# A change to a kernel

A Trainium2 kernel in raw Bass. Each change is traced through the code before it is run; then its result is given, and at the end why.

## The inputs

From the reference program:

~~~python
D_MODEL = 1024
BATCH = 1
SEQ = 256
DEPTH = 2
CHUNK = 64
N_META = 16
D_MIX = D_MODEL
D_POOL = D_MIX // 4
D_CONV = D_MIX // 4
D_RET = D_MIX - D_POOL - D_CONV
POOL_WINDOWS = (2, 4, 8, 16)
N_POOL_GROUPS = len(POOL_WINDOWS)
POOL_GROUP = D_POOL // N_POOL_GROUPS
CONV_WIDTH = 31
RET_HEADS = 4
RET_HEAD_DIM = D_RET // RET_HEADS
ROPE_BASE = 10000.0
D_FF = ((8 * D_MODEL // 3 + 63) // 64) * 64
D_IN = D_POOL + 2 * D_CONV + 4 * D_RET
DEEPNORM_ALPHA = (2.0 * DEPTH) ** 0.25
DEEPNORM_BETA = (8.0 * DEPTH) ** -0.25
LN_EPS = 1e-5
HEAD_DIM = 64
Q_BLOCK = 128
EPS = 1e-6
NEG_INF = -1e30
A_HEADS = 8
A_PATTERNS = ((128, 1), (512, 4), (2048, 16))
B_HEADS = 4
B_DK = 64
B_DV = 128
B_GATE_RANK = 16
B_GATE_TAU = 16.0
B_CHUNK = 64
C_HEADS = 8
C_KV_HEADS = 2
C_WINDOW = 128
D_HEADS = 8
D_Q_RANK = 384
D_KV_RANK = 256
D_NOPE = 64
D_ROPE = 32
D_V = 64
D_FF_2 = -(-8 * D_MODEL // (3 * 256)) * 256
L0_IN = sum(L0_IN_SIZES)
L0_MIX = A_HEADS * HEAD_DIM + B_HEADS * B_DV
def setup_inputs(seed=0):
    out = dict(first_inputs(seed))
    for name, value in second_inputs(seed + 1).items():
        if name != "x":
            out[name + "_2"] = value
    return out
def setup_inputs(seed=0):
    import zlib
    import numpy as np
    out = dict(_drawn_inputs(seed))
    spreads = {}
    factors = {'conv_db': 3.476,
     'conv_ln_b': 6.91,
     'norm_ffn_post_2': 3.329,
     'gla_norm_2': 3.473,
     'mla_q_norm_2': 8.0,
     'mla_kv_norm_2': 7.509}
    for name, (base, spread) in spreads.items():
        noise = np.random.default_rng([zlib.crc32(name.encode()), seed]).standard_normal(out[name].shape)
        drawn = base * np.exp(spread * noise) if base else spread * noise
        out[name] = __import__('jax').numpy.asarray(drawn.astype(out[name].dtype))
    for name, factor in factors.items():
        out[name] = (out[name] * factor).astype(out[name].dtype)
    return out
~~~

## The kernel

This version passes the check below. Parts that the changes do not touch are left out, as marked.

~~~python
from contextlib import ExitStack
import numpy as np
import concourse.bass as bass
from concourse import mybir
F32 = mybir.dt.float32
F32R = mybir.dt.float32r
I32 = mybir.dt.int32
ALU = mybir.AluOpType
ACT = mybir.ActivationFunctionType
AX = mybir.AxisListType
P = 128
D = 1024
# ... lines 13 to 29 left out
SEEN_FROM = [max(0, 64 * ((lo - META) // 64) + META) for lo, _ in KTOK]
# ... lines 31 to 118 left out
def forward(nc, a):
    with ExitStack() as ctx:
# ... lines 121 to 123 left out
        S = SEQ
        def place(name, shape, dt=F32, offset=None):
            if offset is None:
# ... lines 127 to 147 left out
        ones = place("ones", [P, P])
# ... lines 149 to 237 left out
        both = placer(both_at)
# ... lines 239 to 280 left out
        ps = [ctx.enter_context(nc.psum_tensor(f"bank{i}", [P, 512], F32)) for i in range(8)]
# ... lines 282 to 316 left out
        mean_ready = sem("mean_ready")
        var_ready = sem("var_ready")
        mu_ready = sem("mu_ready")
# ... lines 320 to 465 left out
        ODD_UNITS = [(p, t, slice(h, h + 3 - p, 2 - p)) for p in range(2) for t in range(2)
# ... lines 467 to 469 left out
        def same_banks(u, start):
            v = u - 1 if u <= start else u - 2
            return v if v >= 0 and unit_banks(v, start)[0] is unit_banks(u, start)[0] else None
# ... lines 473 to 479 left out
        def _(sp):
# ... lines 481 to 518 left out
            def straight(chunks, raw_use=lambda i: 0, mixed=None):
                for i, (src, blocks) in enumerate(chunks):
# ... lines 521 to 523 left out
                    if mixed is not None and i == CONV_AT:
# ... lines 525 to 545 left out
        def _(pool):
# ... lines 547 to 628 left out
                    add_tiles(squared, sq, S)
        @block.tensor
        def _(pe):
            seen, st, first = Seen(), Stream(), First()
            def mm3(out, w, x, first, last):
                pe.matmul(out, w[0], x[0], start=first, stop=False)
                pe.matmul(out, w[0], x[1], start=False, stop=False)
                return pe.matmul(out, w[1], x[0], start=False, stop=last)
            def wpair(slot, b, n=1):
                return w_hi[:, slot, b * P:(b + n) * P], w_lo[:, slot, b * P:(b + n) * P]
            def hpair(k, lo=0, n=T):
                return hs(h_hi, k, lo, n), hs(h_lo, k, lo, n)
            def gpair(k, n):
                return g_hi[:, k, first.lo:n], g_lo[:, k, first.lo:n]
            def chunk_is_split(ahead, pairs=0):
                return st.value(ahead, pairs, 3)
            def output_sum(n, summed, scaled):
                if scaled:
                    pe.wait_ge(eps_row, 1)
                    pe.matmul(ps[7][:, 0:n], ones[:], var_e[:], start=True, stop=False)
                pe.wait_ge(acc_ready, seen.next(acc_ready))
                pe.matmul(ps[7][:, 0:n], ones[:], acc[:, 0:n], start=not scaled, stop=False)
                seen.skip(y_ready, KD)
                for m in range(summed, KD - 1):
                    pe.wait_ge(squared, seen.at(squared, m + 1))
                    pe.matmul(ps[7][:, 0:n], ones[:], sq[:, m, 0:n], start=False, stop=False)
                pe.wait_ge(squared, seen.next(squared, KD))
                pe.matmul(ps[7][:, 0:n], ones[:], sq[:, KD - 1, 0:n], start=False, stop=True).then_inc(var_ready, 1)
            def shift():
                pe.wait_ge(y0_ready, seen.at(y0_ready, 1))
                pe.matmul(ps[6][:, first.lo:T], ones[:], y[:, 0, first.lo:], start=True, stop=True).then_inc(m0_ready, 1)
            def residual_sums():
                pe.wait_ge(acc_ready, seen.next(acc_ready))
                pe.matmul(ps[6][:, first.lo:T], ones[:], acc[:, first.lo:], start=True, stop=True).then_inc(mean_ready, 1)
                pe.wait_ge(acc2_ready, seen.next(acc2_ready))
                pe.matmul(ps[7][:, first.lo:T], ones[:], acc2[:, first.lo:], start=True, stop=True).then_inc(var_ready, 1)
                seen.skip(squared, KD)
            def last_residual_sums(left=1):
                lo = first.lo
                pe.wait_ge(acc_ready, seen.next(acc_ready))
                pe.matmul(ps[6][:, lo:T], ones[:], acc[:, lo:], start=True, stop=False)
                pe.wait_ge(y_ready, seen.at(y_ready, 0))
                for m in range(KD - left, KD):
                    last = pe.matmul(ps[6][:, lo:T], ones[:], y[:, m, lo:], start=False, stop=m == KD - 1)
                last.then_inc(mean_ready, 1)
                pe.wait_ge(acc2_ready, seen.next(acc2_ready))
                pe.matmul(ps[7][:, lo:T], ones[:], acc2[:, lo:], start=True, stop=False)
                for m in range(KD - left, KD):
                    pe.wait_ge(squared, seen.at(squared, m + 1))
                    last = pe.matmul(ps[7][:, lo:T], ones[:], sqb[:, m % 2, lo:], start=False, stop=m == KD - 1)
                last.then_inc(var_ready, 1)
                seen.skip(squared, KD)
            def upair(k):
                return us(u_hi, k, first.lo, U - first.lo), us(u_lo, k, first.lo, U - first.lo)
            def first_chunk(tiles, banks, n, slot, half=False):
                for k in range(KD):
                    if half and k == KD // 2:
                        pe.wait_ge(w_ready, chunk_is_split(0))
                    pe.wait_ge(h_ready, seen.next(h_ready))
                    lasts = [mm3(bank[:, first.lo:n], wpair(slot, k * tiles + e), hpair(k, first.lo, n - first.lo),
                                 k == 0, k == KD - 1)
                             for e, bank in zip(range(tiles), banks)]
                return lasts
            def shifted_tile(bank, slot, tiles, e, leads, left=0):
                if leads:
                    seen.skip(u_hi_done, KD)
                for k in range(KD):
                    if leads and k == KD - 2:
                        if left:
                            last_residual_sums(left)
                        else:
                            residual_sums()
                    if leads:
                        pe.wait_ge(u_ready, seen.next(u_ready))
                    last = mm3(bank[:, first.lo:U], wpair(slot, k * tiles + e), upair(k), k == 0, k == KD - 1)
                return last
            def sums_are_read():
                pe.wait_ge(var_done, seen.next(var_done))
            def second_sum():
                pe.wait_ge(acc_ready, seen.next(acc_ready))
# ... lines 709 to 714 stand in the diff
                else:
                    pe.wait_ge(w_ready, chunk_is_split(1))
                weights = (wpair(st.wslot(0), 0, UP_BLOCKS), (wx_hi, wx_lo))
                for k in range(KD):
                    if halved and k == KD // 2:
                        pe.wait_ge(w_ready, chunk_is_split(1))
                    x_hi, x_lo = hpair(k, 0, S)
                    pe.wait_ge(u_hi_done, seen.next(u_hi_done))
                    for c, (hi, lo) in enumerate(weights):
                        for e in range(2):
                            b = (2 * k + e) * P
                            pe.matmul(ps[2 * c + e][:, 0:S], hi[:, b:b + P], x_hi, start=k == 0, stop=False)
                            pe.matmul(ps[2 * c + e][:, 0:S], lo[:, b:b + P], x_hi, start=False, stop=False)
                    pe.wait_ge(u_ready, seen.next(u_ready))
                    for c, (hi, lo) in enumerate(weights):
                        for e in range(2):
                            b = (2 * k + e) * P
                            last = pe.matmul(ps[2 * c + e][:, 0:S], hi[:, b:b + P], x_lo, start=False, stop=k == KD - 1)
                        if k == KD - 1:
                            last.then_inc(chunk_used, 1)
                st.flip ^= 1
            def down_by_token():
                for c in range(TOK_CHUNKS):
                    pe.wait_ge(w_ready, chunk_is_split(c))
                    if TOK_UNITS * c < FT:
                        pe.wait_ge(g_ready, seen.at(g_ready, min(FT, TOK_UNITS * (c + 1))))
                    for t in range(2):
                        tok = slice(t * P, (t + 1) * P)
                        for i in range(TOK_UNITS):
                            half, k = divmod(c * TOK_UNITS + i, FT)
                            cols = slice(i * TOK_COLS, (i + 1) * TOK_COLS)
                            last = mm3(ps[4 + 2 * half + t][:, 0:TOK_COLS], (g_hi[:, k, tok], g_lo[:, k, tok]),
                                       (w_hi[:, st.wslot(c), cols], w_lo[:, st.wslot(c), cols]), k == 0, k == FT - 1)
                            if k == FT - 1:
                                last.then_inc(half_done, 1)
                    if c + 1 < TOK_CHUNKS:
                        last.then_inc(chunk_used, 1)
                    if c == 6:
                        pe.wait_ge(eps_row, 2)
                        for t in range(2):
                            last = pe.matmul(ps[0][:, t:t + 1], var_e[:, t * P:(t + 1) * P], ones[:, 0:1],
                                             start=True, stop=True)
                        last.then_inc(tok_mm, 1)
                    elif c == 7:
                        pe.wait_ge(x_ready, 2)
                        pe.wait_ge(eps_col, 1)
                        for b in range(4):
                            t, half = divmod(b, 2)
                            for n in range(4):
                                last = pe.transpose(ps[b][:, n * P:(n + 1) * P],
                                                    h[:, 4 * half + n, META + t * P:META + (t + 1) * P], ident[:])
                            last.then_inc(out_t, 1)
            def ffn_s(by_token=False):
                first_pair(2 if by_token else 1)
                def up(i, j, c=None):
                    pe.wait_ge(w_ready, chunk_is_split(j, i))
                    b = 2 * c if c in (2, 3) else 2 * j
                    if c == 3:
                        pe.wait_ge(sum_in, seen.next(sum_in))
                    elif c in (4, 5):
                        pe.wait_ge(up_free, seen.at(up_free, c - 1))
                    elif c is None:
                        pe.wait_ge(up_free, seen.at(up_free, i * 2 + (j + 1)))
                    for e in range(2):
                        for k in range(KD):
                            last = mm3(ps[b + e][:, 0:S], wpair(st.wslot(j), 2 * k + e), hpair(k, 0, S),
                                       k == 0, k == KD - 1)
                            if (c, e, k) == (2, 0, 3):
                                second_sum()
                    last.then_inc(chunk_used, 1)
                for c in range(2, 6):
                    up(c // 2, c % 2, c)
                with pe.Fori(3, FT // 2) as i:
                    up(i, 0)
                    up(i, 1)
                st.c += FT
                seen.skip(up_free, FT)
                if by_token:
                    down_by_token()
                else:
                    ffn_down(S)
            def ffn_down(n):
                def down(i, j):
                    slot = st.wslot(j)
                    halved = n == T and isinstance(i, int) and (i, j) == (0, 0)
                    if halved:
# ... lines 801 to 807 left out
                    for k in range(FT):
                        if halved and k == DOWN_BLOCKS // 2:
# ... lines 810 to 835 left out
            def ffn(n=T, shifted=0, prelude=False, left=0):
                def up(i, j, c=None):
# ... lines 838 to 844 left out
                    elif not shifted or c is None or c >= 8:
                        pe.wait_ge(up_free, seen.at(up_free, i * 2 + (j + 1)))
                    if c is not None and c < shifted:
# ... lines 848 to 871 left out
            def project_first(tiles, n=T, ready=mix_ready):
                if 0 in tiles:
                    pe.wait_ge(w_ready, chunk_is_split(0))
                for k in tiles:
                    if ready is not None:
# ... lines 877 to 882 left out
            def project_out(n=T, start=1, halved=False):
                for c in range(start, OUT_CHUNKS):
                    for e in range(2):
                        if halved and (c, e) == (start, 0):
# ... lines 887 to 922 left out
            def in_tiles(sizes, order, by_token, tokens, banks, copied, n, between, shifted=0):
# ... lines 924 to 932 left out
                for c, tiles in enumerate(sizes):
# ... lines 934 to 962 left out
                    else:
                        for e in range(tiles):
# ... lines 965 to 967 left out
                            elif e and order[z] in ODD_TOKEN and sizes is ODD_GROUPS:
# ... lines 969 to 991 left out
            for l in range(LAYERS):
# ... lines 993 to 1026 left out
                def variances():
                    pe.wait_ge(ret_sqd, seen.next(ret_sqd, HEADS))
                    for hd in range(HEADS):
                        last = pe.matmul(ps[2][ROWS * hd:ROWS * (hd + 1), 0:T], ones[:, 0:ROWS], o_sq[:, hd, :],
                                         start=True, stop=True)
                    last.then_inc(ret_var, 1)
                def scale_rows():
                    pe.wait_ge(ret_inv, seen.next(ret_inv))
                    pe.wait_ge(ret_y, seen.at(ret_y, 3))
                    for hd in range(HEADS):
                        rows = slice(ROWS * hd, ROWS * (hd + 1))
                        last = pe.matmul(ps[SCALE_BANKS[hd]][:, 0:T], ones[rows, :], rstd[rows, :], start=True, stop=True)
                    last.then_inc(ret_b, 1)
                    seen.skip(ret_y, HEADS)
                def mixers(c):
# ... lines 1042 to 1049 left out
                    elif c == 7:
# ... lines 1051 to 1056 left out
                        for j in range(2):
                            last = pe.matmul(ps[5][:, 0:T], ones[:], conv_y[:, j, :], start=j == 0, stop=j == 1)
                        last.then_inc(conv_mean, 1)
                    elif c == 8:
                        pe.wait_ge(conv_sqd, seen.next(conv_sqd, 2))
                        for j in range(2):
                            last = pe.matmul(ps[5][:, 0:T], ones[:], conv_sq[:, j, :], start=j == 0, stop=j == 1)
# ... lines 1064 to 1082 left out
                in_tiles(IN_GROUPS, IN_ORDER, VALUES, [m for _, m in KTOK], 4, z_copied, T, mixers, DEFER)
# ... lines 1084 to 1101 left out
            def attention(u, units, start, base, q, k, v, ready, v_ready):
                if u < units:
# ... lines 1104 to 1106 left out
                    if before is not None:
# ... lines 1108 to 1112 left out
                if 0 <= u - 3 < units:
# ... lines 1114 to 1118 left out
                    if before is not None:
# ... lines 1120 to 1126 left out
                if 0 <= u - 2 < units:
# ... lines 1128 to 1131 left out
                    if before is not None:
# ... lines 1133 to 1145 left out
            def between(c):
                if c == 2:
                    pe.wait_ge(sum_in, seen.next(sum_in))
                    pe.wait_ge(inv_ready, 1)
                    for t in range(2):
                        last = pe.matmul(ps[7][:, t:t + 1], inv_s[:, t * P:(t + 1) * P], ones[:, 0:1],
# ... lines 1152 to 1207 left out
            def gla_variances():
                pe.wait_ge(gla_sqd, 2)
                pe.wait_ge(at_tc, UN)
                for hd in range(4):
                    last = pe.matmul(ps[6][ROWS * hd:ROWS * (hd + 1), 0:S], ones[:, 0:ROWS], g_sq[:, hd, :],
                                     start=True, stop=True)
                last.then_inc(gla_var, 1)
            def gla_scale_rows():
# ... lines 1216 to 1218 left out
                for hd in range(4):
                    rows = slice(ROWS * hd, ROWS * (hd + 1))
                    last = pe.matmul(ps[GLA_SCALES[hd]][:, 0:S], ones[rows, :], g_std[rows, 0, :],
# ... lines 1222 to 1312 left out
            def weighted(units):
                p, t, _ = ODD_UNITS[units[-1]]
# ... lines 1315 to 1339 left out
            def between(c):
                if c == 2:
                    pe.wait_ge(sum_in, seen.next(sum_in))
                elif c == 3:
                    pe.wait_ge(inv_ready, 3)
                    pe.wait_ge(z2_copied, EVEN_TILES + 2)
                    for t in range(2):
                        last = pe.matmul(ps[1][:, t:t + 1], inv_s[:, t * P:(t + 1) * P], ones[:, 0:1],
                                         start=True, stop=True)
                    last.then_inc(tok_mm, 1)
                    for g, (k0, n) in enumerate(((0, 3), (3, 2))):
# ... lines 1351 to 1353 left out
                        for k in range(n):
                            last = pe.matmul(ps[4 + g][:, 0:S], ones[:], y[:, k0 + k, 0:S],
# ... lines 1356 to 1424 left out
        def _(act):
# ... lines 1426 to 1515 left out
            def last_squares(after, bank, halved):
                split_next(after, 0, 1)
                square_tile(KD - 2)
                if halved:
# ... lines 1520 to 1524 left out
                if halved:
# ... lines 1526 to 1571 left out
            def ffn(after, n=T, l=None, i=None, norm=None):
                def silu(j, i, c):
                    act.wait_ge(chunk_used, st.value(j, i, 2))
                    if norm is not None and c in range(DEFER, 8):
                        act.wait_ge(g_hi_done, seen.at(g_hi_done, c - 1))
                    b = up_bank(norm is not None, j, c)
# ... lines 1578 to 1587 left out
                def up(i, j, c):
                    if norm is not None and c is not None and c < DEFER:
# ... lines 1590 to 1597 left out
                    if norm is not None and c == 5:
# ... lines 1599 to 1602 left out
                    elif c not in ((DEFER, DEFER + 1, 6) if norm is not None else (0,)):
                        split_next(UP_BLOCKS if c is None else up1_blocks(c + 1), i, j + 1)
# ... lines 1605 to 1607 left out
                up1_chunks(act, up, 8 if norm is not None else 2, TAIL_AT[0] - 2)
# ... lines 1609 to 1626 left out
            def ffn_s(after, by_token=False):
                down = UP_BLOCKS if by_token else DOWN_BLOCKS
                def silu(i, j, c):
                    act.wait_ge(q_ready, seen.at(q_ready, i * 2 + (j + 1)))
                    if c is not None and 2 <= c < 6:
                        act.wait_ge(g_hi_done, seen.at(g_hi_done, c - 1))
                    act.activation(sig[:, j, 0:S], q2[:, j, :], ACT.Silu).then_inc(silu_ready, 1)
                def up(i, j, last):
# ... lines 1635 to 1637 left out
                    split_next(down if c is not None and c >= FT - 2 else UP_BLOCKS, i, j + 2)
# ... lines 1639 to 1718 left out
            for t, (_, m) in enumerate(KTOK):
# ... lines 1720 to 1741 left out
            for l in range(LAYERS):
# ... lines 1743 to 1769 left out
                def deferred_copy(c):
                    act.wait_ge(q_ready, seen.next(q_ready))
                    dst, fn = ((ca, ACT.Identity), (cg, ACT.Sigmoid), (xpad, ACT.Identity))[c]
                    for e in range(2):
                        out = dst[:, e, 16:16 + T] if dst is xpad else dst[:, e, :]
# ... lines 1775 to 2038 left out
        def _(dve):
# ... lines 2040 to 2221 left out
            def true_residual(part, done=None, inverted=False):
# ... lines 2223 to 2228 left out
                if done is not None:
# ... lines 2230 to 2270 left out
            def ffn(after, n=T, l=None, i=None, deferred=False):
# ... lines 2272 to 2281 left out
                def up(i, j, c):
                    if deferred and c is not None and c < DEFER:
# ... lines 2284 to 2302 left out
                    elif c not in ((DEFER, DEFER + 1, 6) if deferred else (0,)):
                        split_next(UP_BLOCKS if c is None else up1_blocks(c + 1), i, j + 1)
# ... lines 2305 to 2355 left out
            def ffn_s(after, by_token=False):
# ... lines 2357 to 2372 left out
                def up(i, j, last):
# ... lines 2374 to 2383 left out
                    if c != 2:
                        split_next(down_blocks if c is not None and c >= FT - 2 else UP_BLOCKS, i, j + 2)
# ... lines 2386 to 2405 left out
            def project_out(n=T, l=None, restore=False, halved=False):
                for c in range(OUT_CHUNKS):
                    if halved and c == 2:
                        split_next(2 * KD, 0, c + 1)
                        true_residual(1)
                    elif halved and c == 1:
# ... lines 2412 to 2450 left out
            dve.memset(ones[:], 1.0).then_inc(consts_set, 1)
            seen.skip(up_free, 2)
            for t, (_, m) in enumerate(KTOK):
# ... lines 2454 to 2458 left out
            for t, (_, m) in enumerate(KTOK):
# ... lines 2460 to 2895 left out
def tables():
# ... lines 2897 to 2939 left out
    q = np.ones((P, SEQ))
# ... lines 2941 to 3076 left out
~~~

## The check

Each version is built for the chip and then run in the instruction-level simulator with its race detector on. The run must end, and the outputs must be finite and agree with the reference within bounds. A version can fail by a data race, a semaphore race, a deadlock, NaN or inf, wrong values, a read of memory that it has not written, or a refusal by the build. The simulator fills memory that was never written with NaN and refuses most reads of bytes that still belong to an earlier tile.

## Change 1, to the kernel above

~~~diff
--- before.py
+++ after.py
@@ -709,6 +709,9 @@
                 pe.matmul(ps[7][:, 0:S], ones[:], acc[:, 0:S], start=True, stop=True).then_inc(var_ready, 1)
                 seen.skip(squared, KD)
             def first_pair(halved=0):
+                if halved is not None:
+                    for _ in range(8):
+                        pe.matmul(ps[6][:, 0:P], ones[:], ones[:], start=True, stop=True)
                 if halved:
                     pe.wait_ge(w_ready, chunk_is_split(0))
                     pe.wait_ge(spare_ready, halved)
~~~

### Trace

1. The single hunk adds, at the head of `first_pair`, eight matmuls `pe.matmul(ps[6][:, 0:P], ones[:], ones[:], start=True, stop=True)` guarded by `halved is not None`. They touch bank 6, columns 0 to 127, on all partitions, and read `ones`. No semaphore, slot, `st` or `seen` state changes.

2. When does the guard hold? The default is 0 and the printed call is `first_pair(2 if by_token else 1)`. Neither 0, 1 nor 2 is None, so the eight matmuls run on each `ffn_s` call, ahead of `pe.wait_ge(w_ready, chunk_is_split(0))`.

3. Are the operands legal? `ones = place("ones", [P, P])` is F32, as stationary and moving operand alike. `output_sum` already multiplies `ones[:]` by F32 `acc`. The output has 128 fp32 columns, 512 bytes, inside one 2 KiB bank. Both inputs are in SBUF and the output is in PSUM. The build has no ground to refuse it.

4. Is `ones` written? `dve.memset(ones[:], 1.0).then_inc(consts_set, 1)` runs at the start. The tensor engine's wait on `consts_set` is not printed, but `ones[:]` is used by every statistics matmul before any second-half FFN, so the new reads come after established ones. Nothing printed rewrites it.

5. Do the results damage a later sum? The next printed use of bank 6 in `ffn_s` is `up` with c = 3: b = 2·3 = 6, e = 0, writing `ps[6][:, 0:S]` with `k == 0` as start. The start clears the written bits of the whole bank and overwrites columns 0 to 255. The Trainium skill's TensorE page says matmuls start and complete in program order, so the value 128 left by the new matmuls is gone before c = 3 accumulates. Banks 0 to 3 for `first_pair` and 4, 5 for c = 2 are separate banks, whose bits the new starts do not clear.

6. Is a live value in bank 6 overwritten? `shift`, `residual_sums` and `last_residual_sums` put means there, but over `first.lo:T`, for the T-wide layers. The path into `ffn_s` is S wide. Its `second_sum` writes only `ps[7][:, 0:S]` and increments `var_ready`; no mean sum is present. `output_sum` also writes only `ps[7]`. Neither printed sum of this path needs bank 6.

7. Does another engine still read bank 6? The older candidates are `gla_variances` with `ps[6][ROWS * hd:..., 0:S]` and the attention or scale banks. Their readings feed the mixed activations that the output projection consumes, so they should lie behind its ready waits, though those lines are left out.

8. The nearer candidate is an output tile of the projection. If `output_sum` closes the projection, it waits `acc_ready`, then `squared` for m + 1 up to KD - 1, and lastly `pe.wait_ge(squared, seen.next(squared, KD))`. With KD = 8, all eight tiles have been squared before the last sum. The new matmuls follow those waits on the same queue. The call itself and the bank choice of `project_out` are left out.

9. What does the c = 3 wait on `sum_in` protect? c = 3 uses banks 6 and 7, and `second_sum`, issued within c = 2, puts the square sum in bank 7. Reading that sum is enough to require the wait, so it does not imply a live bank 6. c = 2 takes banks 4 and 5 with no wait of its own beyond `w_ready`, which agrees with output banks being drained by that point. A copy of the last tile running apart from its square would be the remaining risk for bank 6; no printed line shows one.

10. Bank 7 is a different bank, so a reader of the `output_sum` result there cannot collide with writes to bank 6. Waits and increments are unchanged, so no count shifts and no cycle arises: the eight matmuls wait for nothing and are issued before the unchanged `w_ready` wait.

11. Weighing: the values are discarded, and the placement keeps the array busy before a wait. The riskiest access is the first write to `ps[6]` against a late reader. The line that closes it, on the likely path, is the full wait on `squared` in `output_sum`, with c = 3's start flag closing the leftover contents. The residual doubt is the unseen bank table. The forecast is that the version passes, and a data race on bank 6 is the alternative.

Verdict before the run: it passes the check (chance of passing: 72 in 100).

### Result

The version failed with a data race.

~~~text
PsumBankConflict: PSUM bank conflict (core 0): DVE READ(bank6) and the earlier PE WRITE(bank6) both use PSUM bank 6, partitions 0-31, and nothing orders them: the earlier instruction is PE instruction #7952 and engine DVE is only synchronized with PE instructions through #7942.
Prior Instruction I-7113 :  PE Matmult out=[dt.float32@bank6_set:[[512, 128], [1, 128]]] in=[dt.float32@ones_59_set:[[128, 128], [1, 128]], dt.float32@ones_59_set:[[128, 128], [1, 128]]] start_tensor_calc=True stop_tensor_calc=True tile_size=(128, 128) tile_position=(0, 0) 
Current Instruction I-14292 : DVE TensorScalarPtr wait:S[mean_ready]>=6 out=[dt.float32@mu_99_set+16:[[272, 128], [1, 256]]] in=[dt.float32@bank6_set+16:[[512, 128], [1, 256]], 0.0009765625] op0=AluOpType.mult reverse0=False op1=AluOpType.bypass reverse1=False apply_transpose=False is_tensor_scalar_addr=False is_scalar_tensor_tensor=False is_tensor_tensor_scan=False negate_second_output=False  update:S[mu_ready]++1
~~~

## Trying a fix

DVE, waiting for `mean_ready` >= 6, reads columns 16 to 271 of bank 6 and scales them by 1/1024 into `mu`. PE instruction #7952, an added `ps[6]` matmul, writes that bank; DVE is ordered only behind #7942. The shape fits `last_residual_sums` with `first.lo` 16 and T 272: its mean matmul increments `mean_ready`, waits and the bank 7 sum follow, then the eight added matmuls, with no wait for DVE's read. Step 6 wrongly excluded this mean. A repair by another bank needs one whose readers are already behind PE. Bank 7 likely holds an unread sum. Bank 0 is the pair's own, restarted at `k == 0`; its projection readers likely precede `acc_ready`. Waiting for the mean's reader instead would lose the placement before the weight wait.

~~~diff
--- before.py
+++ after.py
@@ -712,5 +712,5 @@
                 if halved is not None:
                     for _ in range(8):
-                        pe.matmul(ps[6][:, 0:P], ones[:], ones[:], start=True, stop=True)
+                        pe.matmul(ps[0][:, 0:P], ones[:], ones[:], start=True, stop=True)
                 if halved:
                     pe.wait_ge(w_ready, chunk_is_split(0))
~~~

Bank 6 keeps its mean until DVE has read it. The first pair later writes `ps[0][:, 0:S]` with start set, so the discarded values vanish, and no count changes. The risk is a late reader of bank 0 that only the `u_hi_done` wait orders; the left-out projection banks hide it. Output tiles must be read before their sums reach `acc_ready`, which makes such a reader unlikely. Chance of passing: 83 in 100.

The patched version passed the check.

The run confirms that, with the eight matmuls in bank 0, the check finds no conflict; the patched version was not run on a chip. It cures the fault, keeps the placement before the weight wait and adds no order. Naming `last_residual_sums` as the source and calling bank 0's readers done before `acc_ready` were guesses at left-out lines: the pass supports the bank choice but does not show which helper made the mean. The try was wrong that waiting for the mean's reader loses the placement: such a wait ahead of the eight matmuls would leave them in front of the weight wait, and would only add an order.

## Why change 1 failed

An increment orders nothing that comes after it on its own queue, so `mean_ready` cannot hold back a later tensor-engine write. Before the change, `first_pair` itself wrote only banks 0 to 3, not bank 6.

The fault is real on a chip too: the Trainium skill's PSUM page says that two engines in one bank and quadrant at once raise an error.

The trace in hindsight. Step 6 went wrong: "no mean sum is present". It took the `first.lo:T` sums to belong only to T-wide layers and read only `second_sum` and `output_sum`. Both printed helpers that increment `mean_ready` write bank 6, and neither waits for the reader of its mean.

Step 9 held that the square sum in bank 7 was enough to account for the wait `pe.wait_ge(sum_in, seen.next(sum_in))`. That wait also stands before the first printed write to bank 6 in `ffn_s`, and the loop runs ahead of it. The "remaining risk" that step 9 names, a copy of the last tile, is not the reader in the message, which reads the mean.

Step 8 relied on `squared`. That count can show that output tiles were consumed; here it does not show that the mean in the message was read. Step 11 repeats the error when it says that this wait closes the first write to `ps[6]` against a late reader. Step 10's unchanged counts rule out neither an unordered write nor a collision. The operand and start-flag reasoning in steps 3 and 5 holds.

To carry over. When matmuls are added, even ones whose results are thrown away, list for the chosen PSUM bank, in the quadrants written, every earlier result still to be read, and find the wait before the first old write there. If the new write sits ahead of that wait, the bank is not free unless another wait already orders its readers, even if its contents are later overwritten with a start flag.
